# A change to a kernel

A Trainium2 kernel in raw Bass. Each change is traced through the code before it is run; then its result is given, and at the end why.

## The inputs

From the reference program:

~~~python
D_MODEL = 1024
BATCH = 1
SEQ = 1024
DEPTH = 2
DEC_BATCH = 8
DEC_SEQ = 4
PAST_LEN = 2048
PAGE_SIZE = 128
N_A_LAYERS = DEPTH // 2
N_B_LAYERS = DEPTH - N_A_LAYERS
SSM_GROUP = 16
SSM_GROUPS = D_MODEL // SSM_GROUP
SSM_STATE = 64
DT_MIN = 1e-3
DT_MAX = 1e-1
HEAD_DIM = 64
HEADS_PER_BRANCH = D_MODEL // HEAD_DIM
KV_HEADS_PER_BRANCH = 4
Q_PER_KV = HEADS_PER_BRANCH // KV_HEADS_PER_BRANCH
BRANCHES = ((128, 1), (512, 4), (2048, 16))
N_BRANCH = len(BRANCHES)
Q_WIDTH = N_BRANCH * HEADS_PER_BRANCH * HEAD_DIM
KV_WIDTH = N_BRANCH * 2 * KV_HEADS_PER_BRANCH * HEAD_DIM
ATTN_OUT = HEADS_PER_BRANCH * HEAD_DIM
D_FF = 4 * D_MODEL
ROPE_THETA = 10000.0
NORM_EPS = 1e-6
MAX_Q_BLOCK = 128
kernel_name = "yoco_s5_dilated_swa_decode_step"
~~~

The reference program's inputs, by name, type and shape:

~~~text
x_prompt: float32 [1, 1024, 1024]
x_sample: float32 [8, 4, 1024]
cache_kv_w128: float32 [8, 128, 2, 4, 64]
cache_kv_w512: float32 [8, 512, 2, 4, 64]
cache_kv_w2048: float32 [8, 2048, 2, 4, 64]
state_ssm_re: float32 [1, 8, 64, 64]
state_ssm_im: float32 [1, 8, 64, 64]
norm_mix: float32 [2, 1024]
norm_ffn: float32 [2, 1024]
ssm_a_re: float32 [1, 64, 64]
ssm_a_im: float32 [1, 64, 64]
ssm_log_dt: float32 [1, 64]
ssm_b_re: float32 [1, 64, 64, 16]
ssm_b_im: float32 [1, 64, 64, 16]
ssm_c_re: float32 [1, 64, 16, 64]
ssm_c_im: float32 [1, 64, 16, 64]
ssm_d: float32 [1, 1024]
w_glu: float32 [1, 1024, 2048]
kv_norm: float32 [1024]
w_kv: float32 [1024, 1536]
w_q: float32 [1, 1024, 3072]
w_o: float32 [1, 1024, 1024]
w_up: float32 [2, 1024, 4096]
w_down: float32 [2, 4096, 1024]
final_norm: float32 [1024]
~~~

## The kernel

This version passes the check below. Parts that the changes do not touch are left out, as marked.

~~~python
import concourse.bass as bass
from concourse import mybir
from contextlib import ExitStack
F32 = mybir.dt.float32
F32R = mybir.dt.float32r
ACT = mybir.ActivationFunctionType
ALU = mybir.AluOpType
AX = mybir.AxisListType
D = 1024
SEQ = 1024
NS, TS = 8, 4
NSMP = NS * TS
NT = SEQ + NSMP
KT = D // 128
TG, TW = 3, NT // 3
G, PST, GC = 64, 64, 16
NQ = G // 2
L = 8
NCH = SEQ // L
# ... lines 20 to 27 left out
RS_AT = H_AT + KT * NT * 4
# ... lines 29 to 33 left out
HIDL_AT = HIDH_AT + 4 * NT * 4
RAW_AT = HIDL_AT + 4 * NT * 4
WH_AT = RAW_AT + 2 * 8192
WL_AT = WH_AT + 2 * 8192
TOP_AT = WL_AT + 2 * 8192
# ... lines 39 to 61 left out
        self.ps = ctx.enter_context(nc.psum_tensor("PS", [128, 8, 512], F32))
# ... lines 63 to 80 left out
    def at(self, name, shape, dt, offset):
        return self.nc.alloc_sbuf_tensor_at(name, shape, dt, offset=self.base + offset)
    def dram(self, name, shape):
        return self.nc.dram_tensor(name, shape, F32).ap()
class Ahead:
# ... lines 86 to 89 left out
    def load(self, sp, slot=None):
        for at, dst, src in self.loads:
            if slot is None or at == slot:
                sp.dma_start(dst, src).then_inc(self.w_in[at], 16)
    def hi(self, act, slot=None):
        for s in range(2) if slot is None else (slot,):
            act.wait_ge(self.w_in[s], self.per_slot)
            self.nc.scalar.activation(self.m.wh[:, s, :], self.m.raw[:, s, :], ACT.Copy).then_inc(self.w_hi, 1)
    def lo(self, dve, slot=None):
        for s in range(2) if slot is None else (slot,):
            dve.wait_ge(self.w_hi, s + 1)
            self.nc.vector.tensor_tensor(self.m.wl[:, s, :], self.m.raw[:, s, :], f32(self.m.wh[:, s, :]),
                                         ALU.subtract).then_inc(self.w_lo, 1)
# ... lines 103 to 105 left out
class Norm:
    def __init__(self, nc, m, gain, at, frees=0, sums=0):
# ... lines 108 to 110 left out
        self.x_free, self.x_hi, self.x_lo, self.squared, self.gathered, self.parts, self.summed, self.mean, self.final = m.norm_signals
# ... lines 112 to 116 left out
    def hi(self, act, k):
        scale = 1.0 if self.gain is None else self.m.gain[:, self.gain, k:k + 1]
        self.nc.scalar.activation(self.m.xh[:, k, :], self.m.h[:, k, :], ACT.Copy, scale=scale).then_inc(self.x_hi, 1)
    def lo(self, dve, k):
        m = self.m
        dve.wait_ge(self.x_hi, self.at8 + k + 1)
        if self.gain is None:
            ins = self.nc.vector.tensor_tensor(m.xl[:, k, :], m.h[:, k, :], f32(m.xh[:, k, :]), ALU.subtract)
        else:
            ins = self.nc.vector.scalar_tensor_tensor(out=m.xl[:, k, :], in0=m.h[:, k, :], scalar=m.gain[:, self.gain, k:k + 1],
                                                      in1=f32(m.xh[:, k, :]), op0=ALU.mult, op1=ALU.subtract)
        ins.then_inc(self.x_lo, 1)
# ... lines 129 to 141 left out
    def split_sum(self, dve):
# ... lines 143 to 145 left out
        self.nc.vector.tensor_tensor(self.sqr[:, 1, :], self.sq[:, 1, :], f32(self.sqr[:, 0, :]), ALU.subtract).then_inc(self.parts, 1)
    def sum_up(self, pe, outs):
        pe.wait_ge(self.parts, self.at2 + 2)
        for out, lo in outs:
# ... lines 150 to 152 left out
        mm.then_inc(self.summed, 1)
# ... lines 154 to 176 left out
def mlp_phase(nc, m, block, phase, ahead, norm, free, w_up, w_down, tail):
# ... lines 178 to 180 left out
    sig = Signals(m, phase)
# ... lines 182 to 186 left out
    def load(sp, c, j):
        raw = m.raw[:, j % 2, :]
        if j < 2:
            src = up_v[:, :, bass.ds(c * 512 + 256 * j, 256)]
            dst = raw.rearrange("p (k n) -> p k n", k=KT)
        else:
            src = down_v[:, bass.ds(c * 4, 4), 512 * (j - 2):512 * (j - 1)]
            dst = raw.rearrange("p (k n) -> p k n", k=4)
        sp.dma_start(dst, src).then_inc(w_in[j % 2], 16)
# ... lines 196 to 208 left out
    def _(act):
        def split_hi(c, j):
            act.wait_ge(w_in[j % 2], 16 * (2 * c + j // 2) + 16)
            nc.scalar.activation(m.wh[:, j % 2, :], m.raw[:, j % 2, :], ACT.Copy).then_inc(w_hi, 1)
        def body(c):
            for j in range(4):
                if j < 2:
                    for i in (2 * j, 2 * j + 1):
# ... lines 217 to 221 left out
                        nc.scalar.activation(m.hidh[:, i, :], m.tmp[:, 1, :], ACT.Copy).then_inc(hid_hi, 1)
# ... lines 223 to 230 left out
    def _(dve):
        def split_lo(c, j):
            dve.wait_ge(w_hi, 4 * c + j + 1)
            nc.vector.tensor_tensor(m.wl[:, j % 2, :], m.raw[:, j % 2, :], f32(m.wh[:, j % 2, :]),
                                    ALU.subtract).then_inc(w_lo, 1)
        def mean(part):
            dve.wait_ge(norm.summed, norm.sums + part + 1)
# ... lines 238 to 244 left out
        def body(c):
            first = isinstance(c, int) and c == 0
            for j in range(4):
                if j < 2:
                    for i in (2 * j, 2 * j + 1):
# ... lines 250 to 255 left out
                        nc.vector.tensor_tensor(m.hidl[:, i, :], m.tmp[:, 1, :], f32(m.hidh[:, i, :]),
                                                ALU.subtract).then_inc(hid_lo, 1)
# ... lines 258 to 334 left out
    sig = Signals(m, phase)
# ... lines 336 to 338 left out
def mix_product_phase(nc, m, block, phase, w, gated, ahead, norm, w_next, before=None, ready=None):
    NB = KT if gated else KT // 2
    sig = Signals(m, phase)
# ... lines 342 to 370 left out
    def _(act):
        def split_hi(b2, s):
            act.wait_ge(w_in[s], per_load * b2 + per_load)
            nc.scalar.activation(m.wh[:, s, :], m.raw[:, s, :], ACT.Copy).then_inc(w_hi, 1)
# ... lines 375 to 400 left out
    def _(dve):
        def split_lo(n, s):
            dve.wait_ge(w_hi, n + 1)
            nc.vector.tensor_tensor(m.wl[:, s, :], m.raw[:, s, :], f32(m.wh[:, s, :]),
                                    ALU.subtract).then_inc(w_lo, 1)
# ... lines 406 to 472 left out
XR_AT = TOP_AT + 4192
GS_AT = XR_AT + 6144
PW_AT = RS_AT
CRI_AT = PW_AT + 2 * 9 * NQ * 4
LAM_AT = CRI_AT + 2 * NQ * GC * 4
SX_AT = LAM_AT + 4 * NQ * 4
WT_AT = SX_AT + 2 * NS * NQ * 4
RSQ_AT = WT_AT + 4 * L * GC * 4
UC = NCH + 2 * NS
SEG = 8
NSEG = NCH // SEG
# ... lines 484 to 487 left out
class S5Mem:
    def __init__(self, m):
        at = m.at
        self.xt = at("XT", [128, L, D], F32, U2_AT)
        self.e = at("E", [128, NQ, 2, 128], F32, EY_AT)
        self.t = at("T", [128, G, 128], F32, EY_AT)
        self.y1 = at("Y1", [128, KT, L, 128], F32, EY_AT)
        self.ur = at("UR", [128, G, L, GC], F32, W_AT)
        self.w = at("W", [128, NQ, 2, L, GC], F32, W_AT)
        self.dgm = [at("DGM0", [32, NQ // 2, GC], F32, XH_AT), at("DGM1", [32, NQ // 2, GC], F32, XL_AT)]
        self.urs = at("URS", [NS, (G + 2) * TS * GC], F32, XS_AT)
# ... lines 499 to 505 stand in the diff
        self.cst = at("CST", [128, 2, 8, PST], F32, XS_AT + 16896)
        self.braw = at("BRAW", [128, 2, NQ, GC], F32, XS_AT + 20992)
        self.arow = at("AROW", [NQ, 3, 128], F32, XS_AT + 25088)
        self.dgr = at("DGR", [NQ, 2, 32], F32, XS_AT + 26624)
        self.ldt = at("LDT", [NQ, 2], F32, XS_AT + 26880)
        self.h0r = at("H0R", [128, 2, 2, 128], F32, XS_AT + 27136)
        self.grow = at("GROW", [1, 2, NQ * GC], F32, XS_AT + 29184)
        self.grows = at("GROWS", [48, 128], F32, XS_AT + 33280)
        self.xr = [at("XR", [128, 2, 512], F32, XR_AT), at("XR2", [128, 2, 512], F32, RAW_AT + 12288)]
        self.pt = at("PT", [128, 2, SEG, NQ], F32, XR_AT + 4096)
        self.strow = at("STROW", [128, 6, 128], F32, XR_AT)
        self.gs = at("GS", [128, KT, NSMP], F32, GS_AT)
        self.pw = at("PW", [128, 2, 9, NQ], F32, PW_AT)
        self.cri = at("CRI", [128, 2, NQ, GC], F32, CRI_AT)
        self.lam = at("LAM", [128, 2, 2, NQ], F32, LAM_AT)
        self.sx = at("SX", [128, 2, NS, NQ], F32, SX_AT)
# ... lines 522 to 531 stand in the diff
        self.pa = at("PA", [128, 1024], F32, H_AT + 12288)
        self.pb = at("PB", [128, 1024], F32, H_AT + 16384)
        self.bb = at("BB", [128, 2, NQ, GC], F32, H_AT + 20480)
        self.junk = at("JUNK", [128, 2, D], F32, H_AT + 24576)
        self.one = at("ONE", [1, 64], F32, H_AT + 32768)
        self.dgmask = at("DGMASK", [32, GC], F32, H_AT + 33024)
    def xr_of(self, u):
        return self.xr[u % 4 // 2][:, u % 2]
    def states(self, lo):
        return self.xs[:, lo:lo + NCH].rearrange("p (s i) a q -> p s i a q", i=SEG)
    def u2v(self):
        return self.u2[:, 0:G * UC].rearrange("p (g j) -> p g j", j=UC)
    def u2_of(self, g, lo, n):
        return self.u2[:, UC * g + lo:UC * g + lo + n]
def bc(ap, axis, n):
    v = ap.unsqueeze(axis)
    shape = list(v.shape)
    shape[axis] = n
    return v.to_broadcast(shape)
class S5:
    def __init__(self, nc, m, s):
        sig = Signals(m, "s5")
# ... lines 554 to 559 left out
        self.sq_smp, self.local, self.carried, self.k_out = (sig(n) for n in ("sq_smp", "local", "carried", "k_out"))
        self.squared, self.rs_step, self.root, self.u_rows, self.u_smp, self.u_zero, self.b_zero = (
            sig(n) for n in ("squared", "rs_step", "root", "u_rows", "u_smp", "u_zero", "b_zero"))
        self.u_turned, self.u_kept, self.s_turned, self.us_kept, self.et_ready, self.et_turned, self.e_kept = (
            sig(n) for n in ("u_turned", "u_kept", "s_turned", "us_kept", "et_ready", "et_turned", "e_kept"))
        self.inc_done, self.inc_kept, self.w_ready, self.t_zero = (sig(n) for n in ("inc_done", "inc_kept", "w_ready", "t_zero"))
        self.xr_in = [sig(f"xr_in{b}") for b in range(4)]
# ... lines 567 to 572 stand in the diff
        pe.wait_ge(self.gelu, 2 * k + 2)
        if k:
            pe.wait_ge(self.x_lo, k)
        else:
            pe.wait_ge(self.st_kept, 1)
        for t in range(L):
            mm = self.nc.tensor.transpose(self.m.ps[:, 6 + t // 4, 128 * (t % 4):128 * (t % 4) + 128], self.s.y1[:, k, t, :], self.m.ident[:])
        mm.then_inc(self.y_turned, 1)
def s5_phase(nc, m, block, s, f, a, outs, ahead):
    ps = m.ps
    S = lambda i: s.scr[:, i, :]
# ... lines 584 to 589 stand in the diff
        return 128 if unit(u)[0] < L else NSMP
    def set_of(x):
# ... lines 592 to 597 stand in the diff
        for i, n in enumerate(("re", "im")):
            sp.dma_start(s.arow[:, i, :], a["ssm_a_" + n][0].rearrange("(q r) p -> q (r p)", r=2)).then_inc(f.row_in, 16)
        sp.dma_start(s.ldt[:], a["ssm_log_dt"][0].rearrange("(q r) -> q r", r=2)).then_inc(f.row_in, 16)
        for i, n in enumerate(("ssm_d", "norm_mix")):
            sp.dma_start(s.dgr[:, i, :], a[n][0].rearrange("(q x) -> q x", x=32)).then_inc(f.row_in, 16)
        sp.dma_start(s.sxt[:], a["x_sample"]).then_inc(f.smp_in, 16)
        for t in range(L):
            sp.dma_start(s.xt[:, t, :], xp[:, t, :]).then_inc(f.x_in[t // 2], 16)
        sp.wait_ge(f.t_zero, 1)
        sp.wait_ge(f.k_kept, 4)
# ... lines 608 to 619 stand in the diff
            sp.dma_start(outs[8 + i].rearrange("a b (q r) p -> (a b q) (r p)", r=2), s.strow[0:NQ, i, :]).then_inc(f.st_out, 16)
            ov = outs[10 + i].rearrange("a n (q r) p -> (a n q) (r p)", r=2)
            for j in range(2):
                sp.dma_start(ov[128 * j:128 * j + 128, :], s.strow[:, 2 + 2 * i + j, :]).then_inc(f.st_out, 16)
        sp.wait_ge(f.st_out, 96)
    @block.gpsimd
    def _(pool):
        pool.dma_start(s.grow[:], a["norm_mix"][0:1].rearrange("l (q r c) -> l r q c", r=2, c=GC)).then_inc(f.g_in, 16)
        for i, n in enumerate(("re", "im")):
            pool.dma_start(s.braw[:, i], a["ssm_b_" + n][0].rearrange("(q r) p c -> (r p) q c", r=2)).then_inc(f.b_in, 16)
        for i, n in enumerate(("re", "im")):
            pool.dma_start(s.cst[:, i], a["ssm_c_" + n][0].rearrange("(b g) c p -> (g c) b p", g=8)).then_inc(f.c_in, 16)
        for i, n in enumerate(("re", "im")):
            hv = a["state_ssm_" + n][0].rearrange("n (q r) p -> (n q) (r p)", r=2)
            pool.dma_start(s.h0r[:, i], hv.rearrange("(j x) y -> x j y", j=2)).then_inc(f.h_in, 16)
        for i, n in enumerate(("norm_mix", "norm_ffn")):
# ... lines 636 to 638 left out
        step = Chain(pool, f.rs_step)
        for x in range(2):
            rs = s.rsq[:, :, set_of(x)]
            if x == 0:
                pool.wait_ge(f.sq_smp, TS)
            else:
                pool.wait_ge(f.squared, L)
# ... lines 646 to 651 left out
        pool.wait_ge(f.u_smp, TS)
        nc.gpsimd.memset(s.bblk[:], 0.0).then_inc(f.b_zero, 1)
        pool.wait_ge(f.b_zero, 1)
        pool.wait_ge(f.u_rows, L)
# ... lines 656 to 658 left out
        def load_x(u):
            t, half = unit(u)
            src = xp[:, t, :] if t < L else xs_rows
            pool.dma_start(s.xr_of(u)[0:h_rows(u), :], src[:, 512 * half:512 * half + 512]).then_inc(f.xr_in[u % 4], 16)
# ... lines 663 to 666 left out
        nc.gpsimd.memset(s.t[:], 0.0).then_inc(f.t_zero, 1)
        pool.wait_ge(f.t_zero, 1)
# ... lines 669 to 677 left out
        ins.then_inc(f.s_state, 1)
        for u in range(4, UNITS):
            pool.wait_ge(f.h_turned, u - 3)
            load_x(u)
    @block.scalar
    def _(act):
        def square(t):
# ... lines 685 to 689 left out
            nc.scalar.activation(s.junk[:, t % 2], s.xt[:, t, :], ACT.Square, accum_out=s.rsq[:, 0, TS + t:TS + t + 1]).then_inc(f.squared, 1)
# ... lines 691 to 702 left out
        def scale_rows(lo, n):
            for t in range(lo, lo + n):
                nc.scalar.activation(s.ur[:, :, t, :], s.xt[:, t, :].rearrange("p (g c) -> p g c", c=GC), ACT.Copy,
                                     scale=s.rsq[:, 1, TS + t:TS + t + 1]).then_inc(f.u_rows, 1)
        def keep_e(ch):
            act.wait_ge(f.et_turned, ch + 1)
            nc.scalar.activation(s.e[:, 4 * ch:4 * ch + 4].rearrange("p q i s -> p (q i s)"), bank4(6, 2), ACT.Copy).then_inc(f.e_kept, 1)
        def keep_u(b):
            act.wait_ge(f.u_turned, b + 1)
            nc.scalar.activation(s.u2v()[:, 4 * b:4 * b + 4, 0:NCH], ps[:, b % 4, :].rearrange("p (g j) -> p g j", j=NCH),
                                 ACT.Copy).then_inc(f.u_kept, 1)
        def keep_sample():
# ... lines 715 to 719 left out
            nc.scalar.activation(s.u2v()[0:64, G - 1, NCH + NS:UC], ps[0:64, 5, 0:NS], ACT.Copy).then_inc(f.us_kept, 1)
        def keep_increments(p):
# ... lines 722 to 725 left out
            nc.scalar.activation(s.sx[:, :, :, 2 * p:2 * p + 2].rearrange("p i n q -> p n i q"), v[:, NCH:NCH + NS],
                                 ACT.Copy).then_inc(f.inc_kept, 1)
# ... lines 728 to 737 left out
        for t in range(4, L):
            square(t)
        act.wait_ge(f.c_t, 1)
        for r, half in enumerate((slice(0, 64), slice(64, 128))):
            for i in range(2):
                src = ps[half, 2 + 2 * i:4 + 2 * i, :].rearrange("p b (q r c) -> p (b q) r c", r=2, c=GC)[:, :, r, :]
                nc.scalar.activation(s.cri[half, i], src, ACT.Copy, scale=-1.0 if i else 1.0).then_inc(f.c_kept, 1)
        act.wait_ge(f.h_t, 1)
        nc.scalar.activation(s.h0[:].rearrange("p i n q -> p (i n q)"), ps[:, 1, :], ACT.Copy)
        nc.scalar.activation(m.gain[:].rearrange("p a k -> p (a k)")[:, 0:48], ps[:, 7, 0:48], ACT.Copy).then_inc(f.c_kept, 1)
# ... lines 748 to 757 left out
        act.wait_ge(f.u_rows, L)
# ... lines 759 to 763 left out
                keep_sample()
        for p in range(16):
            keep_increments(p)
        for b in range(4):
# ... lines 768 to 785 stand in the diff
                                 ACT.Gelu_apprx_tanh).then_inc(f.ys_rows, 1)
        act.wait_ge(f.ys_turned, 1)
        nc.scalar.activation(s.gs[:].rearrange("p k (n t) -> p k t n", t=TS),
                             bank4(6, 2).rearrange("p (k t x) -> p k t x", k=KT, t=TS)[:, :, :, 0:NS], ACT.Copy).then_inc(f.ys_kept, 1)
# ... lines 790 to 803 stand in the diff
                nc.scalar.activation(m.xh[:, k - 1, 0:SEQ], bank4(6, 2), ACT.Copy).then_inc(f.x_hi, 1)
    @block.vector
    def _(dve):
        step = Chain(dve, f.step_v)
        nc.vector.memset(m.eps[:], EPS)
        nc.vector.memset(s.one[:], 1.0)
        nc.vector.memset(s.rsq[:, 0, 0:TS], 1.0).then_inc(f.set0, 1)
# ... lines 811 to 813 left out
        nc.vector.memset(s.pw[:, 0, 0, :], 1.0)
        nc.vector.memset(s.pw[:, 1, 0, :], 0.0)
        nc.vector.memset(s.urs[:, 0:TS * GC], 0.0)
        nc.vector.memset(s.urs[:, (G + 1) * TS * GC:(G + 2) * TS * GC], 0.0)
        dve.wait_ge(f.row_in, 80)
        nc.vector.tensor_copy(s.arow[:, 2, :].rearrange("q (r p) -> q r p", r=2), bc(s.ldt[:], 2, PST))
        nc.vector.tensor_tensor(s.dgr[:, 0, :], s.dgr[:, 0, :], s.dgr[:, 1, :], ALU.mult).then_inc(f.dt_row, 1)
        dve.wait_ge(f.ident_in, 16)
        nc.vector.tensor_tensor(s.dgmask[:], m.ident[0:32, 0:GC], m.ident[0:32, GC:2 * GC], ALU.add).then_inc(f.set0, 1)
# ... lines 823 to 829 left out
        src = S(6)
        for part in PI_PARTS:
            step(nc.vector.scalar_tensor_tensor(out=S(7), in0=S(10), scalar=-part, in1=src, op0=ALU.mult, op1=ALU.add))
            src = S(7)
        step(nc.vector.tensor_scalar(S(7), S(7), PI_MAX, -PI_MAX, ALU.min, ALU.max))
        dve.wait_ge(f.set0, 4)
        for i in range(2):
            nc.vector.tensor_tensor(s.dgm[i][:], bc(s.dgmask[:], 1, NQ // 2), bc(ps[0:32, 0, 96 + 16 * i:112 + 16 * i], 2, GC), ALU.mult)
# ... lines 838 to 873 left out
        def powers(p, lo, n):
            pr, pi = p[:, 0, lo:lo + n, :], p[:, 1, lo:lo + n, :]
# ... lines 876 to 885 left out
        def make_e(ch):
            qs = slice(4 * ch, 4 * ch + 4)
# ... lines 888 to 903 left out
        for r in range(2):
            half = slice(64 * r, 64 * r + 64)
            nc.vector.tensor_copy(s.bblk[half, :, :, 16 * r:16 * r + 16], s.bb[half].rearrange("p i q c -> p q i c")).then_inc(f.params, 1)
        dve.wait_ge(f.c_kept, 5)
        dve.wait_ge(f.u_turned, 16)
        for ch in range(4):
            qs = slice(8 * ch, 8 * ch + 8)
            v = lambda ap: ap[:].rearrange("p (q t c) -> p q t c", q=8, t=L)
            pv = [bc(s.pw[:, i, 1:9, qs].rearrange("p t q -> p q t"), 3, GC) for i in range(2)]
            cr, nci = (bc(s.cri[:, i, qs, :], 2, L) for i in range(2))
# ... lines 914 to 926 left out
        for n in (1, 2, 4):
            powers(s.pt, 0, n)
        for i in range(2):
            nc.vector.tensor_copy(s.lam_seg[:, 0, i], s.pt[:, 0, SEG - 1, :])
        nc.vector.tensor_copy(s.lam_seg[:, 1, 0], s.pt[:, 1, SEG - 1, :])
        step(nc.vector.tensor_scalar(s.lam_seg[:, 1, 1], s.pt[:, 1, SEG - 1, :], -1.0, None, ALU.mult))
# ... lines 933 to 935 left out
        after, tt = s.states(1), s.xtmp
        for i in range(1, SEG):
            x = bc(after[:, :, i - 1].rearrange("p s a q -> p s (a q)"), 2, 2)
            lam = bc(s.lam[:].rearrange("p b a q -> p b (a q)"), 1, NSEG)
            step(nc.vector.tensor_tensor(tt[:].rearrange("p s b a q -> p s b (a q)"), lam, x, ALU.mult))
            step(nc.vector.tensor_tensor(after[:, :, i], after[:, :, i], tt[:, :, 0], ALU.add))
            ins = nc.vector.tensor_tensor(after[:, :, i], after[:, :, i], tt[:, :, 1, ::-1], ALU.add)
            if i < SEG - 1:
# ... lines 944 to 946 left out
        dve.wait_ge(f.s_state, 1)
        for j in range(SEG, NCH, SEG):
            step(nc.vector.tensor_tensor(s.ct[:], s.lam_seg[:], bc(s.xs[:, j], 1, 2), ALU.mult))
            step(nc.vector.tensor_tensor(s.xs[:, j + SEG], s.xs[:, j + SEG], s.ct[:, 0], ALU.add))
            ins = nc.vector.tensor_tensor(s.xs[:, j + SEG], s.xs[:, j + SEG], s.ct[:, 1, ::-1], ALU.add)
            if j < NCH - SEG:
                step(ins)
        ins.then_inc(f.carried, 1)
        def keep_states():
            dve.wait_ge(f.st_t, 1)
            dve.wait_ge(f.h_kept, UNITS)
            nc.vector.tensor_copy(s.strow[0:NQ, 0:2, :].rearrange("p i n -> p (i n)"), ps[0:NQ, 6, 0:256])
            nc.vector.tensor_copy(s.strow[:, 2:6, :].rearrange("p i n -> p (i n)"), ps[:, 7, :]).then_inc(f.st_kept, 1)
        def low(k):
# ... lines 961 to 992 stand in the diff
        tr = nc.tensor.transpose
        pe.wait_ge(f.ident_in, 16)
        pe.wait_ge(f.dt_row, 1)
        for i in range(3):
# ... lines 997 to 1026 left out
        def turn_u(b):
            if b == 0:
                pe.wait_ge(f.u_rows, L)
# ... lines 1030 to 1034 left out
        def turn_sample():
            pe.wait_ge(f.u_smp, TS)
# ... lines 1037 to 1065 left out
        for b in range(4):
            pe.wait_ge(f.w_ready, b + 1)
            if b >= 2:
                pe.wait_ge(f.k_kept, b - 1)
            for mq in range(2 * b, 2 * b + 2):
                col = 128 * (mq % 2)
                out = [ps[32 * x:32 * x + 32, 4 + b % 2, col:col + 128] for x in range(4)]
                for i in range(2):
                    for x in range(4):
                        q = 4 * mq + x
                        nc.tensor.matmul(out[x][:, 0:GC], s.bblk[:, q, i, :], s.cri[:, i, q, :], start=(i == 0), stop=False)
                for x in range(4):
                    q = 4 * mq + x
                    nc.tensor.matmul(out[x][:, 0:GC], m.ident[0:32, 0:32], s.dgm[q // 16][:, q % 16, :], start=False, stop=True)
                for i in range(2):
                    for x in range(4):
                        q = 4 * mq + x
                        mm = nc.tensor.matmul(out[x][:, GC:128], s.bblk[:, q, i, :], s.w[:, q, i, 0:L - 1, :].rearrange("p t c -> p (t c)"),
                                              start=(i == 0), stop=(i == 1))
            mm.then_inc(f.k_done, 1)
        def sample_out(k, x, r, n):
            return ps[32 * x:32 * x + n, 6 + r, 64 * k:64 * k + 64]
        def turn_x(u):
            n = h_rows(u)
            pe.wait_ge(f.xr_in[u % 4], 16 * (u // 4 + 1))
            if u >= 4:
                pe.wait_ge(f.h_kept, u - 3)
            else:
                pe.wait_ge(f.inc_kept, NQ // 2)
            for k in range(4):
# ... lines 1096 to 1115 stand in the diff
                    for x in range(4):
                        half, q = slice(64 * r, 64 * r + 64), 4 * k + x
                        mm = nc.tensor.matmul(sample_out(k, x, r, NS), s.h0[half, i, :, q], s.w[half, q, i, 0:TS, :].rearrange("p t c -> p (t c)"),
# ... lines 1119 to 1125 stand in the diff
        for k in range(KT):
            for t in range(TS):
                for x in range(4):
                    rows = slice(32 * x, 32 * x + 32)
                    c = 128 * (k % 4) + 32 * t
                    mm = nc.tensor.matmul(ps[rows, 6 + k // 4, c:c + 32], s.ysr[rows, k, t, :], m.ident[rows, rows],
                                          start=True, stop=True)
        mm.then_inc(f.ys_turned, 1)
        pe.wait_ge(f.carried, 1)
        pe.wait_ge(f.s_state, 1)
        pe.wait_ge(f.ys_kept, 1)
        for i in range(2):
            tr(ps[0:NQ, 6, 128 * i:128 * i + 128], s.xs[:, NCH, i, :], m.ident[:])
            for j in range(2):
                mm = tr(ps[:, 7, 128 * (2 * i + j):128 * (2 * i + j) + 128],
                        s.sx[:, i, 4 * j:4 * j + 4, :].rearrange("p n q -> p (n q)"), m.ident[:])
# ... lines 1142 to 1158 stand in the diff
N_GR, N_STEPS = 12, 96
CHUNKS = ((0, 384), (384, 384), (768, NT - 768))
KIND = ("kv", "kv", "kv", "q0", "q0", "q0", "vt", "q1", "q1", "q1", "kt", "st")
class AttnMem:
    def __init__(self, m):
        at = m.at
# ... lines 1165 to 1178 left out
        self.raw = at("ARAW", [128, 2, KT, 128], F32, RAW_AT)
        self.wh = at("AWH", [128, 2, KT, 128], F32R, RAW_AT + 8192)
        self.wl = at("AWL", [128, 2, KT, 128], F32R, RAW_AT + 16384)
        self.rope = at("ROPE", [128, 2, NT], F32, RAW_AT + 24576)
        self.qa = at("QA", [128, 2, NT], F32, RAW_AT + 33024)
        self.qb0 = at("QB0", [128, NT], F32, RAW_AT + 41472)
        self.rsv = at("RSV", [128, NT], F32, RAW_AT + 45696)
        self.qs = at("QS", [128, 3, 8, NSMP], F32, TOP_AT + 768)
# ... lines 1187 to 1190 left out
        self.cc = at("CC", [128, 10, NTT, 4], F32, TOP_AT + 9728)
# ... lines 1192 to 1214 left out
        self.cr = at("CR", [64, 512], F32R, SMALL_AT + 1536)
# ... lines 1216 to 1255 left out
class ColTiles:
# ... lines 1257 to 1277 left out
    def hi(self, act, c):
        act.wait_ge(self.w_g, c + 1)
        self.nc.scalar.activation(self.s.wh[:, c % 2], self.s.raw[:, c % 2], ACT.Copy).then_inc(self.w_hi, 1)
    def lo(self, dve, c):
        dve.wait_ge(self.w_hi, c + 1)
        self.nc.vector.tensor_tensor(self.s.wl[:, c % 2], self.s.raw[:, c % 2], f32(self.s.wh[:, c % 2]),
                                     ALU.subtract).then_inc(self.w_lo, 1)
# ... lines 1285 to 1315 left out
class Mixing:
# ... lines 1317 to 1319 left out
        sig = Signals(m, "mi")
# ... lines 1321 to 1323 left out
        self.ex, self.exd, self.step, self.made, self.turned, self.kept = (sig(n) for n in ("ex", "exd", "step", "made", "turned", "kept"))
# ... lines 1325 to 1334 left out
    def load_maxima(self, eng, g, sem):
# ... lines 1336 to 1339 left out
        for r in range(8):
            src = s.mld[g].rearrange("(r i) b t c -> r b t i c", r=8)[r, 0]
            eng.dma_start(s.ml3[:, 0, r].rearrange("p x h -> p (x h)"), src).then_inc(sem, 16)
            src = s.mld[g].rearrange("(e i) b (q h) c -> e b q h i c", e=2, h=2)[r // 4, 1, r % 4]
            eng.dma_start(s.ml3[:, 1, r].rearrange("p x h -> p (x h)"), src).then_inc(sem, 16)
# ... lines 1345 to 1366 left out
    def part(self, g, b, x):
        return self.s.ml[:, g, 2, :, x, :] if b == 2 else self.s.ml3[:, b, :, x, :]
    def dve_maxima(self, dve, g):
        nc, cc = self.nc, self.s.cc
# ... lines 1371 to 1374 left out
        step = Chain(dve, self.step, 6 * g)
# ... lines 1376 to 1380 left out
    def act_exp(self, act, g):
        act.wait_ge(self.ex, g + 1)
        self.nc.scalar.activation(self.s.cc[:, 4:7], self.s.cc[:, 1:4], ACT.Exp).then_inc(self.exd, 1)
    def dve_weights(self, dve, g):
        nc, cc = self.nc, self.s.cc
        dve.wait_ge(self.exd, g + 1)
        step = Chain(dve, self.step, 6 * g + 2)
# ... lines 1388 to 1401 left out
    def act_keep(self, act, g, src):
        if g:
            act.wait_ge(self.ct_out, 16 * g)
        self.nc.scalar.activation(self.s.ct[:], src, ACT.Copy).then_inc(self.kept, 1)
# ... lines 1406 to 1427 left out
    def act_rows(self, act, g):
# ... lines 1429 to 1431 left out
        self.nc.scalar.activation(self.s.cr[:], self.s.cr_raw[:], ACT.Copy).then_inc(self.row_hi, 1)
# ... lines 1433 to 1442 left out
    def dve_rows(self, dve, g):
# ... lines 1444 to 1447 left out
        self.nc.vector.scalar_tensor_tensor(out=s.cr[:], in0=f32(s.cr[:]), scalar=s.low_rows[:, 0:1], in1=s.cr_raw[:], op0=ALU.mult, op1=ALU.add).then_inc(self.rows, 1)
# ... lines 1449 to 1514 left out
        elif x in (14, 15, 19):
            self.dve_weigh(dve, w, (14, 15, 19).index(x))
        elif x in (16, 20):
            self.dve_add(dve, w, (x - 12) // 4)
        elif x in (23, 24, 28):
            self.dve_weigh(dve, w + 1, (23, 24, 28).index(x))
        elif x in (25, 29):
            self.dve_add(dve, w + 1, (x - 21) // 4)
class SampleKeys:
    def __init__(self, nc, m, s):
        sig = Signals(m, "sk")
# ... lines 1526 to 1542 left out
        ps = self.m.ps
# ... lines 1544 to 1558 left out
    def keep_act(self, act, c):
        act.wait_ge(self.turned, c + 1)
        dst, src = self.place(c)
        self.nc.scalar.activation(dst, src, ACT.Copy).then_inc(self.kept[0], 1)
    def keep_dve(self, dve, c):
        dve.wait_ge(self.turned, c + 1)
        dst, src = self.place(c)
        self.nc.vector.tensor_copy(dst, src).then_inc(self.kept[1], 1)
# ... lines 1567 to 1577 left out
def attention_phase(nc, m, block, s, a, outs, w, norm, mlp, mix, keys_s):
    ps = m.ps
# ... lines 1580 to 1590 left out
    sig = Signals(m, "at")
# ... lines 1592 to 1629 left out
    def _(pool):
        def kv_out(n, kind):
# ... lines 1632 to 1635 left out
            if kind == "vt":
                pool.wait_ge(kept, N_IT * n + 7)
                for t in kept_tiles(b):
                    for dst, part in tile_rows(outs[2 + b][0][:, 1].rearrange("t h e -> t (h e)")[:, e], b, t, first):
                        pool.dma_start(dst, s.v[part, n % 3, t, :]).then_inc(v_st, 16)
            elif kind == "kt":
                pool.wait_ge(kept, N_IT * n + 11)
                for i, t in enumerate(kept_tiles(b)):
                    for dst, part in tile_rows(outs[2 + b][0][:, 0].rearrange("t h e -> t (h e)")[:, e], b, t, first):
                        pool.dma_start(dst, s.kout[part, i, :]).then_inc(k_st, 16)
# ... lines 1646 to 1677 left out
    def _(act):
        def keep(i):
# ... lines 1680 to 1682 left out
            if kind == "vt":
# ... lines 1684 to 1686 left out
                nc.scalar.activation(s.v[:, n % 3].rearrange("p t e -> p (t e)"), ps[:, i % 3, :], ACT.Copy).then_inc(kept, 1)
            elif kind == "kt":
# ... lines 1689 to 1691 left out
                nc.scalar.activation(s.kout[:].rearrange("p t e -> p (t e)")[:, 0:w_], ps[:, i % 3, 0:w_], ACT.Copy).then_inc(kept, 1)
            elif kind == "st":
# ... lines 1694 to 1698 left out
                nc.scalar.activation(s.sout[:], ps[0:32, i % 3, 0:64], ACT.Copy).then_inc(kept, 1)
            else:
# ... lines 1701 to 1705 left out
                nc.scalar.activation(s.qa[:, c % 2, lo:lo + k], ps[:, i % 3, 0:k], ACT.Copy).then_inc(kept, 1)
# ... lines 1707 to 1720 left out
        def keep_p(u):
# ... lines 1722 to 1726 left out
            nc.scalar.activation(s.pts[:, u % 2, 0:2, 0:k], ps[:, 5, :].rearrange("p (r n) -> p r n", r=2)[:, :, 0:k],
                                 ACT.Copy).then_inc(p_kept0, 1)
        def keep_o(u):
# ... lines 1730 to 1732 left out
            nc.scalar.activation(s.ot[:, u % RO].rearrange("p j q -> p (j q)"), ps[:, 7, 0:256], ACT.Copy).then_inc(o_kept, 1)
# ... lines 1734 to 1759 left out
    def _(dve):
# ... lines 1761 to 1771 left out
        def rotate(c):
# ... lines 1773 to 1796 left out
            if kind:
                nc.vector.tensor_tensor(by_tile(s.qt[:, n % 2, kind - 1], b, 1), xa, xb, ALU.add)
                nc.vector.tensor_tensor(s.qs[:, b, 2 * g + kind - 1], qa[:, SEQ:NT], qb[:, SEQ:NT], ALU.add).then_inc(roped, 1)
# ... lines 1800 to 1840 left out
        dve.wait_ge(norm.summed, norm.sums + 1)
# ... lines 1842 to 1862 left out
    def _(pe):
# ... lines 1864 to 1897 left out
        def score(u):
# ... lines 1899 to 1905 left out
            for r in range(4):
                half = slice(64 * (r % 2), 64 * (r % 2) + 64)
# ... lines 1908 to 1957 left out
def sample_phase(nc, m, block, s, a, mix, wo, keys_s):
    ps = m.ps
    sig = Signals(m, "sm")
# ... lines 1961 to 2037 left out
    def _(act):
        for sem, n in s.o_stored:
            act.wait_ge(sem, n)
        for u in range(8):
# ... lines 2042 to 2058 left out
            nc.scalar.activation(s.spt[0:96, u % 2, 3, :], ps[0:96, 5, 384:512], ACT.Copy).then_inc(kept_p, 1)
# ... lines 2060 to 2068 left out
        for k in range(KT):
# ... lines 2070 to 2073 left out
            nc.scalar.activation(m.xl[:, k, 0:SEQ], result(k), ACT.Copy).then_inc(x_hi, 1)
            if k == 5:
                act.wait_ge(placed, 8)
                nc.scalar.activation(m.xl[:, :, SEQ:NT], s.at_s[:], ACT.Copy).then_inc(s_hi, 1)
        wo.hi(act, 1)
    @block.vector
    def _(dve):
# ... lines 2081 to 2093 left out
        def place(u):
            g, t = u // 4, u % 4
            dve.wait_ge(picked, u + 1)
            src = ps[0:64, 6, 256:384].rearrange("p (n k r) -> p k n r", n=4, r=2)
# ... lines 2098 to 2101 left out
        def low(k):
            dve.wait_ge(x_hi, k + 1)
            nc.vector.tensor_tensor(m.xh[:, k, 0:SEQ], result(k), f32(m.xl[:, k, 0:SEQ]), ALU.subtract).then_inc(x_lo, 1)
# ... lines 2105 to 2144 left out
        nc.vector.tensor_tensor(m.xh[:, :, SEQ:NT], s.at_s[:], f32(m.xl[:, :, SEQ:NT]), ALU.subtract).then_inc(s_lo, 1)
# ... lines 2146 to 2234 left out
def final_phase(nc, m, block, outs, tail):
    ps, norm, yf = m.ps, tail.norm, tail.yf
    sig = Signals(m, "fin")
# ... lines 2238 to 2269 left out
    def _(act):
# ... lines 2271 to 2275 left out
        for t in range(9):
            n = rows(t)
            act.wait_ge(turned, t + 1)
            nc.scalar.activation(yr[0:n, t, 0:512], ps[0:n, 2 * (t % 3), :], ACT.Copy, scale=fs[0:n, 5, t:t + 1]).then_inc(kept0, 1)
    @block.vector
    def _(dve):
        step = Chain(dve, f_step)
# ... lines 2283 to 2311 left out
        s5, at = S5Mem(m), AttnMem(m)
# ... lines 2313 to 2374 left out
~~~

## The check

Each version is built for the chip and then run in the instruction-level simulator with its race detector on. The run must end, and the outputs must be finite and agree with the reference within bounds. A version can fail by a data race, a semaphore race, a deadlock, NaN or inf, wrong values, a read of memory that it has not written, or a refusal by the build. The simulator fills memory that was never written with NaN and refuses most reads of bytes that still belong to an earlier tile.

## Change 1, to the kernel above

~~~diff
--- before.py
+++ after.py
@@ -499,7 +499,7 @@
         self.xs = at("XS", [128, NCH + 1, 2, NQ], F32, XS_AT)
         self.bblk = at("BBLK", [128, NQ, 2, 32], F32, RAW_AT)
         self.ksb = at("KSB", [128, KT, 128], F32, RAW_AT + 8192)
-        self.ysr = at("YSR", [128, KT, TS, 32], F32, RAW_AT + 8192)
+        self.ysr = at("YSR", [128, KT, TS, 32], F32, XR_AT)
         self.stmp = at("STMP", [128, 2, NS, NQ], F32, WT_AT)
         self.u2 = at("U2", [128, G * UC + 24], F32, U2_AT)
         self.sxt = at("SXT", [NS, TS, D], F32, RAW_AT)
@@ -522,10 +522,8 @@
         self.rsq = at("RSQ", [128, 4, TS + L], F32, RSQ_AT)
         self.lam_seg = at("LAM_SEG", [128, 2, 2, NQ], F32, SMALL_AT + 1312)
         self.xtmp = at("XTMP", [128, NSEG, 2, 2, NQ], F32, H_AT + 4096)
-        self.crot = at("CROT", [128, 2, NSEG - 1, 2, NQ // 2], F32, CRI_AT)
         self.ct = at("CT", [128, 2, 2, NQ], F32, WT_AT)
-        self.c0 = at("C0", [128, NSEG - 1, 2, NQ // 2], F32, WT_AT)
-        self.c1 = at("C1", [128, NSEG - 1, 2, NQ // 2], F32, PW_AT)
+        self.cc = [at(f"C{i}", [128, NSEG - 1, SEG // 2, NQ // 2], F32, RAW_AT + 8192 + 4096 * i) for i in range(2)]
         self.h0 = at("H0", [128, 2, NS, NQ], F32, SMALL_AT + 1824)
         self.scr = at("SCR", [128, 32, NQ], F32, H_AT)
         self.et = at("ET", [128, 2, 4, 2, L, GC], F32, H_AT + 4096)
@@ -567,6 +565,7 @@
         self.h_turned, self.h_kept, self.k_done, self.k_kept = (sig(n) for n in ("h_turned", "h_kept", "k_done", "k_kept"))
         self.ys_done, self.ys_rows, self.ys_turned, self.ys_kept, self.s_state = (
             sig(n) for n in ("ys_done", "ys_rows", "ys_turned", "ys_kept", "s_state"))
+        self.own_done, self.own_kept, self.summed = sig("own_done"), sig("own_kept"), sig("summed")
         self.scanned, self.st_t, self.st_kept, self.st_out, self.y_done, self.gelu, self.y_turned, self.x_hi, self.x_lo = (
             sig(n) for n in ("scanned", "st_t", "st_kept", "st_out", "y_done", "gelu", "y_turned", "x_hi", "x_lo"))
     def turn_y(self, pe, k):
@@ -584,6 +583,7 @@
     xp = a["x_prompt"][0].rearrange("(p t) d -> p t d", p=128)
     xs_rows = a["x_sample"].rearrange("n t d -> (n t) d")
     UNITS = 2 * (L + 1)
+    OWN_KEPT = range(3, KT - 1)
     def unit(u):
         return u % (L + 1), 1 - u // (L + 1)
     def h_rows(u):
@@ -592,6 +592,8 @@
         return slice(TS, TS + L) if x else slice(0, TS)
     def bank4(lo, n):
         return ps[:, lo:lo + n, :].rearrange("p b n -> p (b n)")
+    def y_view(k, r):
+        return s.y1[:, k].rearrange("p t (x r c) -> p r x t c", r=2, c=GC)[:, r]
     @block.sync
     def _(sp):
         sp.dma_start(m.ident[:], a["c_ident"]).then_inc(f.ident_in, 16)
@@ -608,12 +610,10 @@
         tv = s.t[:].rearrange("p (m x r) n -> p m x r n", x=4, r=2)
         for t in range(L):
             for x in range(4):
-                for r in range(2):
-                    sp.dma_start(tv[GC * t:GC * t + GC, :, x, r, GC * t:128],
-                                 s.ksb[32 * x + 16 * r:32 * x + 16 * r + 16, :, 0:128 - GC * t]).then_inc(f.k_out, 16)
+                sp.dma_start(tv[GC * t:GC * t + GC, :, x, 0, GC * t:128],
+                             s.ksb[32 * x:32 * x + 16, :, 0:128 - GC * t]).then_inc(f.k_out, 16)
         ahead.load(sp, 0)
-        sp.wait_ge(f.ys_turned, 1)
-        sp.wait_ge(f.s_state, 1)
+        sp.wait_ge(f.scanned, 2)
         ahead.load(sp, 1)
         sp.wait_ge(f.st_kept, 1)
         for i in range(2):
@@ -768,18 +768,29 @@
             act.wait_ge(f.k_done, b + 1)
             nc.scalar.activation(s.ksb[:, 2 * b:2 * b + 2].rearrange("p m n -> p (m n)"),
                                  ps[:, 4 + b % 2, 0:256], ACT.Copy).then_inc(f.k_kept, 1)
+        act.wait_ge(f.t_zero, 1)
+        act.wait_ge(f.k_kept, 4)
+        tv = s.t[:].rearrange("p (m x r) n -> p m x r n", x=4, r=2)
+        for t in range(L):
+            for x in range(4):
+                act.dma_start(tv[GC * t:GC * t + GC, :, x, 1, GC * t:128],
+                              s.ksb[32 * x + 16:32 * x + 32, :, 0:128 - GC * t]).then_inc(f.k_out, 16)
         act.wait_ge(f.params, 2)
         act.wait_ge(f.w_ready, 4)
         for u in range(UNITS):
             t, half = unit(u)
             if u == UNITS // 2:
+                for k in OWN_KEPT:
+                    act.wait_ge(f.own_done, k - OWN_KEPT[0] + 1)
+                    for r in range(2):
+                        nc.scalar.activation(y_view(k, r), ps[:, 2 * (k % 3) + r, :].rearrange("p (x t c) -> p x t c", x=4, c=GC),
+                                             ACT.Copy).then_inc(f.own_kept, 1)
                 act.wait_ge(f.local, 1)
             act.wait_ge(f.h_turned, u + 1)
             n = h_rows(u)
             nc.scalar.activation(m.h[:, 4 * half:4 * half + 4, 128 * t:128 * t + n],
                                  ps[:, u % 4, :].rearrange("p (k c) -> p k c", k=4)[:, :, 0:n], ACT.Copy).then_inc(f.h_kept, 1)
         act.wait_ge(f.ys_done, 1)
-        act.wait_ge(f.k_out, 1024)
         for r in range(2):
             nc.scalar.activation(s.ysr[:, :, :, GC * r:GC * r + GC],
                                  ps[:, 6 + r, :].rearrange("p (k t c) -> p k t c", k=KT, c=GC),
@@ -790,14 +801,17 @@
         ahead.hi(act, 0)
         act.wait_ge(f.ys_kept, 1)
         for k in range(KT + 1):
-            if k == 3:
+            if k == 6:
                 ahead.hi(act, 1)
             if k < KT:
-                act.wait_ge(f.y_done, k + 1)
                 for r in range(2):
-                    nc.scalar.activation(s.y1[:, k].rearrange("p t (x r c) -> p r x t c", r=2, c=GC)[:, r],
-                                         ps[:, 2 * (k % 3) + r, :].rearrange("p (x t c) -> p x t c", x=4, c=GC),
-                                         ACT.Gelu_apprx_tanh).then_inc(f.gelu, 1)
+                    if k in OWN_KEPT:
+                        act.wait_ge(f.summed, 2 * (k - OWN_KEPT[0]) + r + 1)
+                        src = y_view(k, r)
+                    else:
+                        act.wait_ge(f.y_done, k + 1)
+                        src = ps[:, 2 * (k % 3) + r, :].rearrange("p (x t c) -> p x t c", x=4, c=GC)
+                    nc.scalar.activation(y_view(k, r), src, ACT.Gelu_apprx_tanh).then_inc(f.gelu, 1)
             if k:
                 act.wait_ge(f.y_turned, k)
                 nc.scalar.activation(m.xh[:, k - 1, SEQ:NT], s.gs[:, k - 1], ACT.Copy)
@@ -961,32 +975,40 @@
             dve.wait_ge(f.x_hi, k + 1)
             nc.vector.tensor_tensor(m.xl[:, k, SEQ:NT], s.gs[:, k], f32(m.xh[:, k, SEQ:NT]), ALU.subtract)
             nc.vector.tensor_tensor(m.xl[:, k, 0:SEQ], bank4(6, 2), f32(m.xh[:, k, 0:SEQ]), ALU.subtract).then_inc(f.x_lo, 1)
-            if k == 3 or k == 5:
-                ahead.lo(dve, k // 5)
+            if k == 3 or k == 6:
+                ahead.lo(dve, k // 6)
+        def sum_own(k):
+            dve.wait_ge(f.y_done, k + 1)
+            for r in range(2):
+                v = ps[:, 2 * (k % 3) + r, :].rearrange("p (x t c) -> p x t c", x=4, c=GC)
+                nc.vector.tensor_tensor(y_view(k, r), v, y_view(k, r), ALU.add).then_inc(f.summed, 1)
         dve.wait_ge(f.carried, 1)
-        dve.wait_ge(f.k_done, 4)
+        dve.wait_ge(f.k_out, 1024)
+        dve.wait_ge(f.h_turned, UNITS)
         for half in range(2):
             qs = slice(NQ // 2 * half, NQ // 2 * half + NQ // 2)
-            c, cr = s.states(0)[:, 1:NSEG, 0, :, qs], s.crot[:, half]
-            nc.vector.tensor_scalar(cr[:, :, 0], c[:, :, 1], -1.0, None, ALU.mult)
-            step(nc.vector.tensor_copy(cr[:, :, 1], c[:, :, 0]))
-            for i in range(SEG - 1):
-                x = after[:, 1:NSEG, i, :, qs]
-                pr, pi = (bc(bc(s.pt[:, j, i, qs], 1, 2), 1, NSEG - 1) for j in range(2))
-                nc.vector.tensor_tensor(s.c0[:], c, pr, ALU.mult)
-                step(nc.vector.tensor_tensor(s.c1[:], cr, pi, ALU.mult))
-                step(nc.vector.tensor_tensor(x, x, s.c0[:], ALU.add))
-                ins = nc.vector.tensor_tensor(x, x, s.c1[:], ALU.add)
-                if i < SEG - 2:
-                    step(ins)
-                else:
-                    ins.then_inc(f.scanned, 1)
-                    dve.wait_ge(f.scanned, half + 1)
-                if half and i == 1:
-                    keep_states()
-                if half and i == 4:
-                    low(0)
+            for part, (lo, n) in enumerate(((0, SEG // 2), (SEG // 2, SEG // 2 - 1))):
+                c0, c1 = (s.cc[j][:, :, 0:n] for j in range(2))
+                carry = [bc(s.states(0)[:, 1:NSEG, 0, j, qs], 2, n) for j in range(2)]
+                pw = [bc(s.pt[:, j, lo:lo + n, qs], 1, NSEG - 1) for j in range(2)]
+                for j, op in enumerate((ALU.subtract, ALU.add)):
+                    x = after[:, 1:NSEG, lo:lo + n, j, qs]
+                    nc.vector.tensor_tensor(c0, carry[0], pw[j], ALU.mult)
+                    step(nc.vector.tensor_tensor(c1, carry[1], pw[1 - j], ALU.mult))
+                    step(nc.vector.tensor_tensor(x, x, c0, ALU.add))
+                    ins = nc.vector.tensor_tensor(x, x, c1, op)
+                    if part and j:
+                        ins.then_inc(f.scanned, 1)
+                        dve.wait_ge(f.scanned, half + 1)
+                    else:
+                        step(ins)
+                    if half and not part and not j:
+                        keep_states()
+                    if half and part and not j:
+                        low(0)
         for k in range(1, KT):
+            if k + 1 in OWN_KEPT:
+                sum_own(k + 1)
             low(k)
     @block.tensor
     def _(pe):
@@ -1096,20 +1118,31 @@
                 mm = tr(ps[:, u % 4, 128 * k:128 * k + n], s.xr_of(u)[0:n, 128 * k:128 * k + 128], m.ident[0:n, 0:n])
             mm.then_inc(f.h_turned, 1)
         def take_u(k):
-            if k >= 3:
-                pe.wait_ge(f.gelu, 2 * k - 4)
+            if k in OWN_KEPT:
+                if k - 3 in OWN_KEPT:
+                    pe.wait_ge(f.own_kept, 2 * (k - 3 - OWN_KEPT[0]) + 2)
+            elif k > 3:
+                pe.wait_ge(f.summed, 2 * (k - 3 - OWN_KEPT[0]) + 2)
             for j in range(8):
                 g = 8 * k + j
-                nc.tensor.matmul(ps[:, 2 * (k % 3) + j % 2, 128 * (j // 2):128 * (j // 2) + 128], s.u2_of(g, 0, NCH), s.t[:, g, :],
-                                 start=(j < 2), stop=False)
-        for u in range(UNITS):
+                mm = nc.tensor.matmul(ps[:, 2 * (k % 3) + j % 2, 128 * (j // 2):128 * (j // 2) + 128], s.u2_of(g, 0, NCH), s.t[:, g, :],
+                                      start=(j < 2), stop=(k in OWN_KEPT and j >= 6))
+            return mm
+        for u in range(UNITS // 2):
             turn_x(u)
         pe.wait_ge(f.k_out, 1024)
+        pe.wait_ge(f.h_kept, UNITS // 2)
+        pe.wait_ge(f.k_kept, 4)
         for k in range(KT):
             for r in range(2):
                 for x in range(4):
                     g = 8 * k + 2 * x + r
                     nc.tensor.matmul(sample_out(k, x, r, 32), s.u2_of(g, NCH + NS, 32), s.t[:, g, 0:64], start=(k == 0), stop=False)
+        for k in OWN_KEPT:
+            take_u(k).then_inc(f.own_done, 1)
+        pe.wait_ge(f.own_kept, 2 * len(OWN_KEPT))
+        for u in range(UNITS // 2, UNITS):
+            turn_x(u)
         for k in range(KT):
             for i in range(2):
                 for r in range(2):
@@ -1119,7 +1152,6 @@
                                          start=False, stop=(k == KT - 1 and i == 1))
         mm.then_inc(f.ys_done, 1)
         pe.wait_ge(f.h_kept, UNITS)
-        pe.wait_ge(f.k_kept, 4)
         for k in range(3):
             take_u(k)
         pe.wait_ge(f.ys_rows, 2)
@@ -1142,17 +1174,23 @@
         mm.then_inc(f.st_t, 1)
         for k in range(KT):
             pe.wait_ge(f.scanned, k // 4 + 1)
+            if k in OWN_KEPT:
+                if k - 3 in OWN_KEPT:
+                    pe.wait_ge(f.summed, 2 * (k - 3 - OWN_KEPT[0]) + 2)
+                else:
+                    pe.wait_ge(f.gelu, 2 * k - 4)
             for x in range(4):
                 for i in range(2):
                     for r in range(2):
                         half, q = slice(64 * r, 64 * r + 64), 4 * k + x
                         mm = nc.tensor.matmul(ps[:, 2 * (k % 3) + r, 128 * x:128 * x + 128], s.xs[half, 0:NCH, i, q],
-                                              s.w[half, q, i].rearrange("p t c -> p (t c)"), start=False, stop=(x == 3 and i == 1))
+                                              s.w[half, q, i].rearrange("p t c -> p (t c)"),
+                                              start=(k in OWN_KEPT and x == 0 and i == 0), stop=(x == 3 and i == 1))
             mm.then_inc(f.y_done, 1)
             if k:
                 f.turn_y(pe, k - 1)
-                if k + 2 < KT:
-                    take_u(k + 2)
+                if k + 1 < KT and k + 1 not in OWN_KEPT and k + 1 > 2:
+                    take_u(k + 1)
         f.turn_y(pe, KT - 1)
 RO = 4
 N_IT, LEAD = 12, 6
~~~

### Trace

1. The diff, hunk by hunk.
   - `ysr` moves from RAW_AT+8192 to XR_AT.
   - `crot`, `c0`, `c1` go; `cc` (C0, C1) appears at RAW_AT+8192 and RAW_AT+12288.
   - Semaphores `own_done`, `own_kept`, `summed` are added, with `OWN_KEPT = range(3, 7)` and `y_view`.
   - SP issues only the r=0 copies into T, and `ahead.load(sp, 1)` waits `scanned` 2 instead of `ys_turned` and `s_state`.
   - ACT issues the r=1 copies, evacuates own products for k=3..6 at u=9, loses its `k_out` wait, runs `hi(1)` at k=6, and takes gelu from `y1` for own k.
   - DVE replaces the scan's carry correction and adds `sum_own`; `lo(1)` moves to k=6.
   - PE splits `turn_x` into 0..8 and 9..17, runs `take_u(3..6)` between them, and changes start flags and waits.

2. T copies. Each queue issues 8*4=32 DMAs of 16, so the total is 1024. Every wait on `k_out` is for 1024, the full sum, so no partial count can satisfy it. ACT waits `t_zero` 1 and `k_kept` 4 before issuing, so the memset of T and the `ksb` writes are complete. Sources and destinations of r=0 and r=1 are disjoint. ACT may issue plain DMAs (HWDGE).

3. `ysr` in XR. Its size is 8*4*32*4 = 4096 bytes, so it ends where `pt` (XR_AT+4096) begins. It shares bytes with `xr[0]` and `strow`. ACT writes it after `act.wait_ge(f.ys_done, 1)`, which PE raises after `turn_x(17)`; every `xr` read is then over, and every `xr` load was waited for through `xr_in`. `strow` is written after `st_t`, which follows the PE reads of `ysr` in PE order. The old `k_out` wait guarded `ksb` under the former address and has nothing left to guard there.

4. `cc`. NSEG is 16, so each is 15*4*16*4 = 3840 bytes. C0 lies over `ksb`, C1 over XR2. Could a T copy still read `ksb`, or PE still read XR2? DVE has `dve.wait_ge(f.k_out, 1024)` and `dve.wait_ge(f.h_turned, UNITS)` first. The dropped `k_done` 4 wait protected `cri` from `crot`, which no longer exists. Raw slot 1 covers both C tiles; its load waits `scanned` 2, reached after the last read of them. The dropped `s_state` is implied because DVE waits `s_state` before `carried`; `ys_turned` mattered for the old `ysr`, and what else it covered in raw slot 1, `ksb` and XR2, is covered by DVE's `k_out` and `h_turned` waits before `scanned`.

5. Carry arithmetic. Carry is `xs[8s]`, s=1..15, shape [128,15,n,16] after `bc(...,2,n)`; `pw` is [128,15,n,16]. Parts cover i=0..3 and 4..6. For j=0: re*pr - im*pi. For j=1: re*pi + im*pr, through `pw[1-j]`. That is the complex product with pt[i], the power i+1. The seventh position was already carried. Each read of c0 follows a step on the later c1 instruction, and each rewrite follows a step or the `scanned` wait. The last add of each half carries `scanned`, giving 1 and 2.

6. Own products and T/Y1 aliasing. T and Y1 both start at EY_AT; `y1[:,k]` occupies 4096 bytes, exactly t groups 8k..8k+7. Does ACT's write of `y1[:,3]` destroy T still wanted? The sample matmuls over all groups precede `take_u(3)` on PE, and `own_done` is attached to the last matmul of `take_u(k)`. The Trainium skill's TensorE page says matmuls start and complete in program order. Later `take_u` calls use k=0,1,2,7, whose T lies outside y1[3..6]. That closes it.

7. Banks in the early pass. k=3 uses 0,1; k=4 uses 2,3; k=5 uses 4,5; k=6 uses 0,1. PE first waits `h_kept` 9 (banks 0..3 read) and `k_kept` 4 (banks 4,5 read). `take_u(6)` waits `own_kept` 2, both copies of k=3. Before `turn_x(9)` PE waits `own_kept` 8. Sample sums sit open in banks 6,7, which nothing else writes there. Own groups start at j<2 and stop at j>=6, once per bank.

8. Deadlock around u=9. ACT needs `own_done` 1..4 before `local`; PE gives them after `h_kept` 9, already raised by ACT. PE then needs only ACT's `own_kept`. Pool's `load_x(u)` waits `h_turned` u-3: unit 9 needs 6, given. DVE waits `h_turned` 18 only after its part leading to `local`; the line raising `local` is left out, but `local` precedes that wait if raised by the local scan as before.

9. Main PE loop. k=3 writes banks 0,1 after `gelu` 2, k=4 after 4, k=5 after 6: the readers of k=0,1,2. k=6 waits `summed` 2, the reader of k=3. `take_u(7)`, issued in trip 6, waits `summed` 4, the reader of banks 2,3 for k=4. Start is true at x=0, i=0 for each r, hence once per bank. By the skill's PSUM page this clears the bank's bits, so x=1..3 overwrite at i=0 and add at i=1. For k=0,1,2,7 start stays False on top of `take_u`.

10. Could DVE, ACT and PE form a cycle?
   - `low(0)` in half 1 needs `x_hi` 1: ACT trip 1 needs `y_done` 2 and `y_turned` 1. From DVE, PE trips 0 and 1 need only `scanned` 1 and `st_kept`, and `st_kept` came from `keep_states` one part earlier.
   - DVE k=2: `sum_own(3)` needs `y_done` 4. PE trip 3 needs `x_lo` 1 from the previous `turn_y(1)`, given.
   - ACT trip 3 needs `summed` 1 and 2, then `y_turned` 3; `turn_y(2)` needs `x_lo` 2, given by `low(1)` before the sum.
   - DVE k=5: `sum_own(6)` needs `y_done` 7; PE trip 6 needs `x_lo` 4 through `turn_y(4)`, given by `low(3)`.
   - Trip 6's `turn_y(5)` needs `gelu` 12, from `summed` 6 at DVE k=4, and `x_lo` 5.
   - PE trip 7: `take_u(7)` is in, `y_done` 8 follows. No cycle appears.

11. `sum_own` operands: one PSUM input, one SBUF input, fp32 output in place with equal patterns. The write into `y1` is after ACT's copy through `own_kept` and `y_done`; gelu waits `summed` 2(k-3)+r+1. No bank is shared with another engine at that time, since the bank is rewritten only after `summed`.

12. Weights ahead: `hi(1)` opens ACT trip 6 and `lo(1)` follows `low(6)`, which needs `x_hi` 7 from ACT trip 7, so `w_hi` 2 is already coming. The load depends only on `scanned` 2.

13. Weighing. No fault was found on any schedule. The riskiest new access is ACT's store of own products over T, closed by `take_u(k).then_inc(f.own_done, 1)` behind all sample matmuls; next is C1 over XR2, closed by the `h_turned` wait. What remains uncertain is the left-out lines and the semaphore count. The version is expected to pass.

Verdict before the run: it passes the check (chance of passing: 88 in 100).

### Result

The version passed the check. It also gave the right result on a Trainium2 chip.

## Why change 1 passed

A near version read memory that it had not written, or went out of bounds:

~~~text
RuntimeError: Attempt to read data for sbuf tensor T_65 (id: 22) accessed memory that's potentially conflicting with
  - Y1_66 (line 82, 
~~~

From that version to this one:

~~~diff
--- before.py
+++ after.py
@@ -1134,4 +1134,9 @@
         pe.wait_ge(f.h_kept, UNITS // 2)
         pe.wait_ge(f.k_kept, 4)
+        for k in range(KT):
+            for r in range(2):
+                for x in range(4):
+                    g = 8 * k + 2 * x + r
+                    nc.tensor.matmul(sample_out(k, x, r, 32), s.u2_of(g, NCH + NS, 32), s.t[:, g, 0:64], start=(k == 0), stop=False)
         for k in OWN_KEPT:
             take_u(k).then_inc(f.own_done, 1)
@@ -1139,9 +1144,4 @@
         for u in range(UNITS // 2, UNITS):
             turn_x(u)
-        for k in range(KT):
-            for r in range(2):
-                for x in range(4):
-                    g = 8 * k + 2 * x + r
-                    nc.tensor.matmul(sample_out(k, x, r, 32), s.u2_of(g, NCH + NS, 32), s.t[:, g, 0:64], start=(k == 0), stop=False)
         for k in range(KT):
             for i in range(2):
~~~

`T` and `Y1` both stand at `EY_AT`. Group g of `T` takes 128*4 = 512 bytes, so `y1[:,k]`, 8*128*4 = 4096 bytes, covers exactly groups 8k to 8k+7. The change makes ACT store own products into `y1` for k = 3 to 6, which destroys groups 24 to 55 of `T` in the middle of the phase.

The sample products read `s.t[:, g, 0:64]` for all 64 groups. They are right only because their loop stands before `take_u(k).then_inc(f.own_done, 1)`. ACT waits `own_done` before each store, that increment rides on a matmul issued after the sample matmuls, and the Trainium skill's TensorE page states that matmuls start and complete in program order.

In the near version the sample loop stands after `pe.wait_ge(f.own_kept, 2 * len(OWN_KEPT))` and `turn_x(17)`, so its reads of groups 24 to 55 come after the stores. The message says a read of `T_65` meets bytes that belong to `Y1_66`; the message as printed does not name the reading instruction, but the two versions differ only in the place of this loop, so it is one of these matmuls. The rule comes from the message: most reads of bytes last written under another tensor's name are refused, these matmuls' reads among them. `take_u` for 0, 1, 2 and 7 reads groups outside that range.

The trace in hindsight. The forecast was right. Step 6 decided it: it asked whether the store into `y1` destroys `T` still wanted and closed it with the sample loop's place before `own_done`, the order that the near version lacks. Step 5 is false in "the seventh position was already carried" if positions are counted from one: parts 0 to 3 and 4 to 6 update seven of the eight positions of `after` in a segment, and what the `carried` loop had done is the eighth, index 7, of segments 1 to 15. Step 8 rested partly on a left-out line, the raising of `local`; the pass settles the deadlock doubt of step 8 for this version, and the doubt about the semaphore count.

To carry over. When a change stores a result early into a buffer that shares bytes with an operand, list every remaining read of the bytes that the store overwrites, other products' reads included, and check that each precedes the signal the store waits for.
